# A change to a kernel

A Trainium2 kernel in raw Bass. Each change is traced through the code before it is run; then its result is given, and at the end why.

## The inputs

From the reference program:

~~~python
D_MODEL = 1024
BATCH = 1
SEQ = 1024
DEPTH = 1
CHUNK = 64
D_MIX = D_MODEL
D_CONV = D_MIX // 2
CONV_GROUPS = 8
CONV_WIDTH = 31
HEAD_DIM = 64
N_HEADS = (D_MIX - D_CONV) // HEAD_DIM
N_KV = 2
GROUP = N_HEADS // N_KV
WINDOW = 128
WINDOW_CHUNKS = WINDOW // CHUNK
IN_COLS = 2 * D_CONV + N_HEADS * HEAD_DIM + 2 * N_KV * HEAD_DIM
N_EXPERTS = 32
TOP_K = 4
D_FF = D_MODEL
SWIGLU_LIMIT = 7.0
SWIGLU_ALPHA = 1.702
EXPERT_BLOCK = 128
EPS = 1e-5
kernel_name = "hybrid_conformer_swa_sink_moe_block"
_drawn_inputs = setup_inputs
def setup_inputs(seed: int = 0) -> dict:
    key = jax.random.key(seed)
    ks = jax.random.split(key, 20)
    f32 = jnp.float32
    nrm = lambda k, shape, s: jax.random.normal(k, shape, f32) * s
    return {
        "x": nrm(ks[0], (BATCH, SEQ, D_MODEL), 1.0),
        "norm1_g": 1.0 + nrm(ks[1], (D_MODEL,), 0.02),
        "w_in": nrm(ks[2], (D_MODEL, IN_COLS), D_MODEL ** -0.5),
        "conv_w": nrm(ks[3], (CONV_WIDTH, D_CONV), CONV_WIDTH ** -0.5),
        "conv_b": nrm(ks[4], (D_CONV,), 0.02),
        "conv_ln_g": 1.0 + nrm(ks[5], (D_CONV,), 0.02),
        "conv_ln_b": nrm(ks[6], (D_CONV,), 0.02),
        "q_norm_g": 1.0 + nrm(ks[7], (HEAD_DIM,), 0.02),
        "k_norm_g": 1.0 + nrm(ks[8], (HEAD_DIM,), 0.02),
        "sinks": nrm(ks[9], (N_HEADS,), 1.0),
        "w_out": nrm(ks[10], (D_MIX, D_MODEL), D_MIX ** -0.5),
        "norm2_g": 1.0 + nrm(ks[11], (D_MODEL,), 0.02),
        "router_w": nrm(ks[12], (D_MODEL, N_EXPERTS), D_MODEL ** -0.5),
        "router_b": nrm(ks[13], (N_EXPERTS,), 0.01),
        "w1": nrm(ks[14], (N_EXPERTS, D_MODEL, 2 * D_FF), D_MODEL ** -0.5),
        "b1": nrm(ks[15], (N_EXPERTS, 2 * D_FF), 0.02),
        "w2": nrm(ks[16], (N_EXPERTS, D_FF, D_MODEL), D_FF ** -0.5),
        "b2": nrm(ks[17], (N_EXPERTS, D_MODEL), 0.02),
    }
def setup_inputs(seed=0):
    import zlib
    import numpy as np
    out = dict(_drawn_inputs(seed))
    spreads = {}
    factors = {'q_norm_g': 6.055, 'k_norm_g': 3.577, 'sinks': 4.121, 'b1': 5.498, 'b2': 6.289}
    for name, (base, spread) in spreads.items():
        noise = np.random.default_rng([zlib.crc32(name.encode()), seed]).standard_normal(out[name].shape)
        drawn = base * np.exp(spread * noise) if base else spread * noise
        out[name] = __import__('jax').numpy.asarray(drawn.astype(out[name].dtype))
    for name, factor in factors.items():
        out[name] = (out[name] * factor).astype(out[name].dtype)
    return out
~~~

## The kernel

This version passes the check below. Parts that the changes do not touch are left out, as marked.

~~~python
from contextlib import ExitStack
import numpy as np
import concourse.bass as bass
from concourse import mybir
P = 128
SEQ, D = 1024, 1024
NT = SEQ // P
KD = D // P
D_CONV, WIDTH = 512, 31
CT = D_CONV // P
PAD = WIDTH - 1
HD, NH, NKV = 64, 8, 2
GROUP = NH // NKV
QKV = NH * HD + 2 * NKV * HD
CHUNK = 64
WIN = 3 * CHUNK
NE, TOPK, FF = 32, 4, 1024
MT = FF // P
SLOTS = 256
WIDTHS = [128, 136, 144, 152, 176, 192, 256]
TQ = 64
QMAX = NE + SEQ * TOPK // SLOTS
ROW = D + NE
# ... lines 24 to 29 stand in the diff
    ALU, ACT, AX = mybir.AluOpType, mybir.ActivationFunctionType, mybir.AxisListType
    ds = bass.ds
    x2 = x.rearrange("b s d -> (b s) d")
# ... lines 33 to 36 left out
    with ExitStack() as ctx:
        ctx.enter_context(nc.allow_non_contiguous_dma(reason="small constants"))
        def sb(name, shape, dt=f32):
            return ctx.enter_context(nc.sbuf_tensor(name, shape, dt))
# ... lines 41 to 58 left out
        g1 = part(120, 2, SLOTS)
        sg = part(122, 2, SLOTS)
# ... lines 61 to 72 left out
        qT = part(7.5, GROUP, P)
        S = part(9.5, NH, WIN)
# ... lines 75 to 94 left out
        kT = part(176.5, CHUNK + SEQ)
# ... lines 96 to 101 left out
        ones_f = sb("ones_f", [P, P])
# ... lines 103 to 109 left out
        qcol = sb("qcol", [P, 1])
# ... lines 111 to 139 left out
        rkd = sb("rkd", [P, NT, NE])
        rank = sb("rank", [P, NT, NE])
        cum = sb("cum", [P, 2, 16 + NE])
# ... lines 143 to 157 stand in the diff
        idxf = sb("idxf", [P, 2])
        spots = sb("spots", [P, 2, 4])
        idx_q = sb("idx_q", [P, 8], i32)
        copies = sb("copies", [P, P])
        quad = sb("quad", [P, 4])
        quad_id = sb("quad_id", [P, 1])
        lnv = sb("lnv", [P, 2, NT // 2])
        lnr = sb("lnr", [P, 2, NT // 2])
        b1c = sb("b1c", [P, 2 * MT])
# ... lines 167 to 169 left out
        bank = [ctx.enter_context(nc.psum_tensor(f"bank{b}", [P, HALF], f32)) for b in range(8)]
# ... lines 171 to 176 left out
        b2_in, ident_ready, consts = sem("b2_in"), sem("ident_ready"), sem("consts")
# ... lines 178 to 183 left out
        qt_mm, qt_ev, s_mm, s_ev = sem("qt_mm"), sem("qt_ev"), sem("s_mm"), sem("s_ev")
        m_ready, e_ready, p_ready = sem("m_ready"), sem("e_ready"), sem("p_ready")
        pt_mm, pt_ev, o_mm, o_ev = sem("pt_mm"), sem("pt_ev"), sem("o_mm"), sem("o_ev")
# ... lines 187 to 197 left out
        rank_mm, diag_ready, tab_mm, tab_ready = (sem(n) for n in ("rank_mm", "diag_ready", "tab_mm", "tab_ready"))
        w1_in = [sem(f"w1_in{c}") for c in range(2)]
        w2_in = [sem(f"w2_in{c}") for c in range(2)]
        oh_ready, idx_mm, idx_ready = sem("oh_ready"), sem("idx_mm"), sem("idx_ready")
        gath_in = [sem(f"gath_in{h}") for h in range(2)]
        first_tok_ready = sem("first_tok_ready")
        quad_in, gate_in, g2_in, spots_ready, spread_mm, idx_q_ready = (sem(n) for n in (
            "quad_in", "gate_in", "g2_in", "spots_ready", "spread_mm", "idx_q_ready"))
        xt_mm, xt_ev, cur_ready = sem("xt_mm"), sem("xt_ev"), sem("cur_ready")
        hid_mm, hid_free, g1_ready, sg_ready, sg_free, act_ready = (sem(n) for n in (
            "hid_mm", "hid_free", "g1_ready", "sg_ready", "sg_free", "act_ready"))
        y_mm, yT_ev, yt_mm, yt_ev = sem("y_mm"), sem("yT_ev"), sem("yt_mm"), sem("yt_ev")
        added = [sem(f"added{i}") for i in range(2)]
        pool_past = sem("pool_past")
        dve_own, act_own, pool_own, dve_loop = sem("dve_own"), sem("act_own"), sem("pool_own"), sem("dve_loop")
# ... lines 213 to 236 left out
        def load_b2(sp, e):
            src = b2[e:e + 1, :] if isinstance(e, int) else b2[ds(e, 1), :]
            sp.dma_start(b2_rows, src.to_broadcast([P, D])).then_inc(b2_in, 16)
        @block.sync
        def _(sp):
# ... lines 242 to 262 left out
            for g in range(NKV):
                lo = D_CONV + g * GROUP * HD
                sp.dma_start(w_o[g * HD:(g + 1) * HD, CT:KD, :],
                             w_out[lo:lo + GROUP * HD, :].rearrange("(j p) n -> p j n", p=HD)).then_inc(wo_in, 16)
            sp.wait_ge(conv_done, 2)
            sp.dma_start(g2_row, norm2_g.rearrange("(o n) -> o n", o=1).to_broadcast([P, D])).then_inc(g2_in, 16)
            for t in range(NT):
# ... lines 270 to 272 left out
                if t == 3:
                    sp.wait_ge(pt_ev, 3 * NT)
# ... lines 275 to 286 left out
                sp.wait_ge(gath_in[h], 16)
            for c in range(2):
# ... lines 289 to 295 stand in the diff
                    sp.wait_ge(hid_mm, q * MT + (4 * c + 4 - MT))
                    load_w1(sp, c, e)
# ... lines 298 to 308 left out
        def gather_first(pool):
            pool.wait_ge(idx_ready, 1)
            pool.sem_inc(pool_past, 1)
# ... lines 312 to 315 left out
        def gather_gates(pool):
            for h in range(2):
                pool.indirect_dma_start(out=gsel[:, h, :], out_offset=None, in_=gates_d,
                                        in_offset=bass.IndirectOffsetOnAxis(ap=idx_next[:, h:h + 1], axis=0)
                                        ).then_inc(gate_in, 16)
        def gather_quads(pool, n):
            pool.wait_ge(idx_q_ready, n)
            pool.sem_inc(pool_past, 1)
# ... lines 324 to 327 left out
        def add_rows(pool, h, rows):
            n = rows.shape[0]
            pool.indirect_dma_start(out=out2, out_offset=bass.IndirectOffsetOnAxis(ap=idx_cur[0:n, h:h + 1], axis=0),
                                    in_=rows, in_offset=None, compute_op=ALU.add).then_inc(added[h], 16)
        @block.gpsimd
        def _(pool):
            own = [0]
            def link(ins):
                own[0] += 1
                ins.then_inc(pool_own, 1)
                pool.wait_ge(pool_own, own[0])
# ... lines 339 to 345 left out
            pool.sem_inc(ident_ready, 1)
# ... lines 347 to 367 left out
            pool.sem_inc(consts, 1)
            def glu(i):
                pool.wait_ge(glu_ev, 2 * (i + 1))
                c, h = divmod(i, 2)
                pool.tensor_tensor(zT[:, c, PAD + h * HALF:PAD + (h + 1) * HALF], sigb[:, i % 2, :],
                                   valb[:, i % 2, :], ALU.mult).then_inc(z_ready, 1)
# ... lines 374 to 400 left out
            link(pool.memset(zeros, 0.0))
            for i in range(2):
# ... lines 403 to 414 stand in the diff
                    pool.wait_ge(added[i], q * 16 + 16)
                pool.sem_inc(pool_past, 1)
                add_rows(pool, 0, ytok[:, 0, :])
                with pool.If(over < 1):
# ... lines 419 to 421 left out
            for i in range(2):
                pool.wait_ge(added[i], n_pass * 16 + 16)
            pool.wait_ge(gate_in, n_pass * 32 + 32)
# ... lines 425 to 434 stand in the diff
            def take_y(b):
                a.wait_ge(yt_mm, q2 + b + 1)
                if b == 0:
                    a.wait_ge(cur_ready, q + 1)
                    for i in range(2):
                        a.wait_ge(added[i], q * 16 + 16)
                lo = b * HALF
                a.activation(ytok[:, 0, lo:lo + HALF], bank[4 + b][:], ACT.Copy, scale=gate_cur[:, 0:1])
                a.activation(ytok[:, 1, lo:lo + HALF], bank[7][:], ACT.Copy, scale=gate_cur[:, 1:2]
                             ).then_inc(yt_ev, 1)
            def take_rows(b):
                a.wait_ge(yt_mm, q2 + b + 1)
                a.sem_inc(y_mm, KD // 2)
                if b == 0:
                    a.wait_ge(cur_ready, q + 1)
                    for i in range(2):
                        a.wait_ge(added[i], q * 16 + 16)
                a.activation(ytok[:, 0, b * HALF:(b + 1) * HALF], bank[4 + b][:], ACT.Copy,
# ... lines 453 to 461 stand in the diff
                take_yT(6)
                take_yT(7)
                take_y(1)
        @block.scalar
        def _(a):
            own = [0]
            def link(ins):
                own[0] += 1
                ins.then_inc(act_own, 1)
                a.wait_ge(act_own, own[0])
            def rows(v, n):
                return v.rearrange("(r c) -> r c", r=n)
            small = [(rows_b1, b1.rearrange("e (m c) -> (e m) c", c=P).rearrange("(g r) c -> r g c", r=P)),
                     (rw[:], router_w.rearrange("(k p) e -> p k e", p=P)),
                     (sink[:], rows(sinks, 1).to_broadcast([P, NH])),
                     (rb[:], rows(router_b, 1).to_broadcast([P, NE]))]
# ... lines 478 to 499 left out
            def take_gate(i, src):
                if i >= 2:
                    a.wait_ge(z_ready, i - 1)
                a.activation(sigb[:, i % 2, :], src[:], ACT.Sigmoid).then_inc(glu_ev, 1)
            def take_val(i, src):
                a.activation(valb[:, i % 2, :], src[:], ACT.Copy).then_inc(glu_ev, 1)
            def tap_zero(i):
                c, h = divmod(i, 2)
                a.wait_ge(z_ready, i + 1)
                a.activation(cT[:, c, h * HALF:(h + 1) * HALF], zT[:, c, h * HALF:(h + 1) * HALF], ACT.Identity,
                             scale=col(CW + c * WIDTH), bias=col(CB + c)).then_inc(first_tap, 1)
# ... lines 511 to 526 left out
            def take_qT(s):
                a.wait_ge(qt_mm, s + 1)
                a.activation(qT, bank[6][:].rearrange("p (j q) -> p j q", j=GROUP), ACT.Copy, scale=col(QG))
                a.activation(kT[:, CHUNK + s * P:CHUNK + (s + 1) * P], bank[7][:, 0:P], ACT.Copy, scale=col(KG)
                             ).then_inc(qt_ev, 1)
            def take_scores(s):
                if s == 0:
                    a.wait_ge(s_clear, 1)
# ... lines 535 to 542 stand in the diff
                    a.activation(S[CHUNK:P, 2 * b:2 * b + 2, CHUNK:], src[CHUNK:P, :, CHUNK:], ACT.Copy,
                                 scale=HD ** -0.5).then_inc(s_ev, 1)
            def exps(s):
# ... lines 546 to 552 left out
            def normalize(s):
                a.wait_ge(e_ready, s + 1)
                a.wait_ge(rden_ready, s + 1)
                for h in range(NH):
                    p_ = prob[:, h, CHUNK:]
                    last = a.activation(p_, p_, ACT.Copy, scale=rden[:, h:h + 1])
                last.then_inc(p_ready, 1)
            def take_PT(s):
                for g in range(NKV):
                    a.wait_ge(pt_mm, 3 * s + g + 1)
                    a.activation(PTc[:, g * GROUP:(g + 1) * GROUP, :],
                                 bank[g][:].rearrange("p (j q) -> p j q", j=GROUP), ACT.Copy).then_inc(pt_ev, 1)
                a.wait_ge(pt_mm, 3 * s + 3)
                a.activation(PTp, bank[older_bank(s)][:].rearrange("p (j q) -> p j q", j=NH), ACT.Copy
                             ).then_inc(pt_ev, 1)
            def take_o(s):
                a.wait_ge(o_mm, s + 1)
                a.activation(aT[:, :, s * P:(s + 1) * P], bank[o_bank(s)][:].rearrange("p (j q) -> p j q", j=GROUP), ACT.Copy
                             ).then_inc(o_ev, 1)
# ... lines 572 to 577 left out
            def swish(h):
                for c in range(CT):
                    a.wait_ge(cn_done, CT * h + c + 1)
                    src = cT[:, c, h * HALF:(h + 1) * HALF]
                    a.activation(src, src, ACT.Silu, bias=col(LB + c), scale=col(LG + c)).then_inc(mix_ready, 1)
# ... lines 583 to 663 left out
            for i in range(4):
                a.wait_ge(xt_mm, i + 1)
                for k in (2 * i, 2 * i + 1):
                    last = a.activation(xT[:, k, :], bank[6 + i % 2][:, (k % 2) * SLOTS:(k % 2 + 1) * SLOTS], ACT.Copy)
# ... lines 668 to 674 stand in the diff
        OWN = 32
        def take_codes(v):
            return v.tensor_copy(idf[:], bank[6][:, 0:4])
        def take_idx(v, dst):
            codes = idf[:].rearrange("p (h c) -> p c h", c=2)
            return v.scalar_tensor_tensor(dst, codes[:, 0], float(P), codes[:, 1], ALU.mult, ALU.add)
        def dve_pass(v, q, e, e_next, prep, one_hots):
            q8 = v.snap(q * 8)
            q32 = v.snap(q * OWN)
            own = [0]
            def link(ins):
                own[0] += 1
                ins.then_inc(dve_loop, 1)
                v.wait_ge(dve_loop, q32 + own[0])
            link(v.tensor_copy(b1c[:], b1T[:, ds(e * (2 * MT), 2 * MT)]))
            def hidden_a(m):
                r = m % 2
                if m >= 2:
                    v.wait_ge(act_ready, q8 + (m - 1))
                v.wait_ge(hid_mm, q8 + m + 1)
                v.tensor_scalar(g1[:, r, :], bank[r][:, 0:SLOTS], b1c[:, m:m + 1], LIMIT, ALU.add, ALU.min
                                ).then_inc(g1_ready, 1)
                v.tensor_scalar(l1[:, r, :], bank[r][:, SLOTS:], b1c[:, MT + m:MT + m + 1], LIMIT + 1.0,
                                ALU.add, ALU.min).then_inc(hid_free, 1)
            def hidden_b(m):
                r = m % 2
                v.wait_ge(sg_ready, q8 + m + 1)
                own[0] += 1
                v.tensor_tensor(tt[:, r, :], g1[:, r, :], sg[:, r, :], ALU.mult).then_inc(dve_loop, 1)
                v.wait_ge(dve_loop, q32 + own[0])
# ... lines 705 to 710 stand in the diff
                if m < MT - 1:
# ... lines 712 to 737 stand in the diff
                ins = v.transpose(xT[:, :, g * 32:(g + 1) * 32], gath_q[:, g, :].rearrange("p (k r) -> p k r", k=KD))
                if g % 2 == 1:
                    ins.then_inc(xt_ev, 1)
            v.sem_inc(dve_loop, OWN - own[0])
            v.wait_ge(b2_in, q * 16 + 16)
            for b in range(2):
                v.wait_ge(yt_ev, q * 2 + b + 1)
                for h in range(2):
                    y = ytok[:, h, b * HALF:(b + 1) * HALF]
                    last = v.scalar_tensor_tensor(y, b2_rows[:, b * HALF:(b + 1) * HALF], gate_cur[:, h:h + 1], y,
                                                  ALU.mult, ALU.add)
            last.then_inc(y_ready, 1)
        @block.vector
        def _(v):
            own = [0]
            def link(ins):
                own[0] += 1
                ins.then_inc(dve_own, 1)
                v.wait_ge(dve_own, own[0])
# ... lines 757 to 759 left out
            def norm_x(t):
                v.wait_ge(xrs, t + 1)
                v.tensor_scalar(xin[:, t, :], xin[:, t, :], rs[:, 0, t:t + 1], None, ALU.mult).then_inc(u_ready, 1)
            def take_uT(g):
                h, k = divmod(g, KD)
                v.wait_ge(ut_mm, g + 1)
                v.tensor_scalar(uT[:, k, h * HALF:(h + 1) * HALF], bank[7][:], col(G1 + k), None, ALU.mult
# ... lines 767 to 776 left out
            link(v.tensor_reduce(fold[:], ident[:].rearrange("p (g e) -> p e g", g=4), AX.X, ALU.add))
            v.tensor_copy(copies[:].rearrange("p (q e) -> p q e", q=4), fold[:].unsqueeze(1).to_broadcast([P, 4, NE])
                          ).then_inc(fold_ready, 1)
# ... lines 780 to 785 stand in the diff
            v.wait_ge(b1_mm, 1)
            link(v.tensor_copy(b1T[:], bank[5][:]))
            b1v = b1T[:].rearrange("p (e s) -> p e s", e=NE)
            v.tensor_scalar_add(b1v[:, :, MT:], b1v[:, :, MT:], 1.0).then_inc(b1_done, 1)
# ... lines 790 to 796 left out
            def tap(c, lo, hi, j):
# ... lines 798 to 802 left out
                if c == CT - 1 and j == WIDTH - 1:
                    v.sem_inc(conv_done, 1)
# ... lines 805 to 809 left out
            def norm_qk(s, blocks):
# ... lines 811 to 821 left out
                v.tensor_tensor(qn[:, GROUP], qs[:, HALF:HALF + P].rearrange("p (g d) -> p g d", g=NKV),
                                r[:, NH:10].unsqueeze(2).to_broadcast([P, NKV, HD]), ALU.mult).then_inc(qn_ready, 1)
            def softmax_a(s):
                v.wait_ge(s_ev, 4 * s + 4)
# ... lines 826 to 838 left out
            def deviation(h):
                v.wait_ge(var_mm, h + 1)
                v.tensor_scalar_add(lnv[:, h, :], bank[4][:, 0:NT // 2], EPS).then_inc(lvar, 1)
            def rescale(h):
                v.wait_ge(ln_mm, h + 1)
                v.wait_ge(cen_done, CT * (h + 1))
                for c in range(CT):
                    t_ = cT[:, c, h * HALF:(h + 1) * HALF]
                    v.tensor_tensor(t_, t_, bank[4][:], ALU.mult).then_inc(cn_done, 1)
            some_taps(16, EARLY)
            norm_qk(0, EARLY)
            for s in ATTN:
# ... lines 851 to 860 stand in the diff
                    some_taps(4, blocks)
                if s >= 1:
# ... lines 863 to 874 left out
            def residual(t, sides=(0, 1)):
# ... lines 876 to 878 left out
                for b in sides:
                    v.wait_ge(wo_mm, 2 * t + b + 1)
                    v.tensor_tensor(hb[:, t % 4, b * HALF:(b + 1) * HALF], bank[mixed_bank(t) + b][:],
                                    xh[:, t % 2, b * HALF:(b + 1) * HALF], ALU.add).then_inc(h_ready if b else h_half, 1)
# ... lines 883 to 893 left out
            def route(t):
# ... lines 895 to 911 left out
                v.tensor_scalar(vrow[:, t % 2, D:ROW], gg[:], gs[:, 2:3], None, ALU.mult).then_inc(gate_ready, 1)
# ... lines 913 to 932 left out
            link(v.scalar_tensor_tensor(rka[:, :, 0], tokid[:], nE[:, 0:1], pos_mm[:, :, 0], ALU.add, ALU.subtract))
            link(v.tensor_tensor(rkd[:, :, 0], pos_mm[:, :, 0], rka[:, :, 0], ALU.subtract))
            link(v.tensor_tensor(rkd[:, :, 0], rkd[:, :, 0], Mf[:, :, 0], ALU.mult))
            link(v.tensor_tensor(r8[:], rka[:, :, 0], rkd[:, :, 0], ALU.add))
            def prep(ranks, base):
                return v.tensor_scalar(r8[:], ranks, base, None, ALU.subtract)
            def one_hots():
                for t in range(NT):
                    last = v.tensor_scalar(onehot[:, t, :], iota_s[:], r8[:, t:t + 1], None, ALU.is_equal)
                last.then_inc(oh_ready, 1)
            one_hots()
            v.tensor_copy(pos[:], pos_mm)
# ... lines 945 to 951 stand in the diff
            for i in range(5):
                k = 1 << i
                link(v.tensor_tensor(cum[:, (i + 1) % 2, 16:], cum[:, i % 2, 16:], cum[:, i % 2, 16 - k:16 + NE - k],
                                     ALU.add))
            last_pass = cum[:, 1, 16:]
            link(v.tensor_scalar(tb[:, 0, :], last_pass, qcol[:], None, ALU.is_le))
            link(v.tensor_tensor(tb[:, 1, :], tb[:, 0, :], last_pass, ALU.mult))
            v.tensor_reduce(tc[:, 0:1], tb[:, 0, :], AX.X, ALU.add)
            link(v.tensor_reduce(tc[:, 1:2], tb[:, 1, :], AX.X, ALU.max))
            link(v.tensor_scalar(tb[:, 0, :], iota_e[:], tc[:, 0:1], None, ALU.is_equal))
            link(v.tensor_tensor(tb[:, 1, :], tb[:, 0, :], nE[:], ALU.mult))
            v.tensor_reduce(tc[:, 2:3], tb[:, 1, :], AX.X, ALU.add)
            link(v.tensor_tensor(tc[:, 3:4], qcol[:], tc[:, 1:2], ALU.subtract))
            link(v.tensor_scalar_mul(tc[:, 3:4], tc[:, 3:4], float(SLOTS)))
            link(v.tensor_tensor(tc[:, 4:5], tc[:, 2:3], tc[:, 3:4], ALU.subtract))
            link(v.tensor_scalar(tb[:, 0, 0:len(WIDTHS) - 1], limits[:], tc[:, 4:5], None, ALU.is_lt))
            link(v.tensor_reduce(tc[:, 5:6], tb[:, 0, 0:len(WIDTHS) - 1], AX.X, ALU.add))
# ... lines 969 to 975 stand in the diff
            link(v.tensor_scalar(t1(AT), t1(VALID), -float(TQ), float(TQ), ALU.mult, ALU.add))
            link(v.tensor_tensor(t1(TIER), t1(TIER), t1(AT), ALU.add))
            v.tensor_scalar(diag[:, 0:TQ], of_pass, t1(TIER), None, ALU.mult).then_inc(diag_ready, 1)
            v.wait_ge(tab_mm, 1)
            link(v.tensor_copy(hits, bank[1][:, 0:TQ]))
            link(v.tensor_scalar(circ, hits, hits[:, 0:1], None, ALU.subtract))
            link(v.tensor_scalar(keys, circ, 0.0, float(len(WIDTHS)), ALU.is_lt, ALU.mult))
            link(v.tensor_tensor(circ, circ, keys, ALU.add))
            link(v.scalar_tensor_tensor(keys, circ, float(TQ), iota_q[:], ALU.mult, ALU.add))
            link(v.tensor_tensor(circ, keys, of_pass, ALU.mult))
            link(v.tensor_reduce(t1(OWN_KEY), circ, AX.X, ALU.add))
            link(v.tensor_scalar(circ, keys, t1(OWN_KEY), None, ALU.is_lt))
# ... lines 988 to 1008 stand in the diff
            link(v.tensor_tensor(rka[:], rka[:], nE[:].unsqueeze(1).to_broadcast([P, NT, NE]), ALU.add))
            link(v.tensor_tensor(rkd[:], pos[:], rka[:], ALU.subtract))
            link(v.tensor_tensor(rkd[:], rkd[:], Mf[:], ALU.mult))
            link(v.tensor_tensor(rank[:], rka[:], rkd[:], ALU.add))
# ... lines 1013 to 1019 stand in the diff
                dve_pass(v, q, e, e_next, prep, one_hots)
        def pe_pass(pe, q, n, slots_to_tokens):
            mm = pe.matmul
            q2, q4, q8 = pe.snap(q * 2), pe.snap(q * 4 + 4), pe.snap(q * 8)
            q16, q32 = pe.snap(q * 16 + 16), pe.snap(q * 32 + 32)
            for m in range(MT):
                if m % 4 == 0:
                    pe.wait_ge(w1_in[m // 4], q32)
                pe.wait_ge(hid_free, q8 + m + 1)
                for side in range(2):
                    lo = side * FF + m * P
                    for k in range(KD):
                        if m == 0 and side == 0 and k == 0:
                            pe.wait_ge(xt_ev, q4)
                        last = mm(bank[m % 2][:, side * SLOTS:side * SLOTS + n],
# ... lines 1035 to 1043 stand in the diff
            def down(d, ms):
                if 0 in ms:
                    if d % 4 == 0:
                        pe.wait_ge(w2_in[d // 4], q16)
                    pe.wait_ge(yT_ev, q8 + d + 1)
                for m in ms:
                    if d == 0 or (d == 1 and m == MT - 1):
                        pe.wait_ge(act_ready, q8 + m + 1)
                    last = mm(bank[2 + d % 2][:, 0:n],
                              w2_sb[:, m, d * P:(d + 1) * P], act[:, m, 0:n],
                              start=m == 0, stop=m == MT - 1)
                if MT - 1 in ms:
                    last.then_inc(y_mm, 1)
            def trans_y(d):
                pe.wait_ge(yT_ev, q8 + d + 3)
# ... lines 1059 to 1067 left out
            def down_rows(b, ms):
# ... lines 1069 to 1071 left out
                for m in ms:
                    if b == 0:
                        pe.wait_ge(act_ready, q8 + m + 1)
# ... lines 1075 to 1094 left out
        def _(pe):
            mm = pe.matmul
# ... lines 1097 to 1130 left out
                gated(i, 1, bank[2 * i + 1])
                gated(i, 0, bank[2 * i]).then_inc(glu_mm, 1)
            pe.wait_ge(wcv_in[1], 32)
# ... lines 1134 to 1140 stand in the diff
                gated(unit_of(s), 0, bank[7]).then_inc(val_mm, 1)
            def proj_q(s):
                if s == 0:
# ... lines 1144 to 1147 left out
                for k in range(KD):
                    last = mm(bank[4][:], uT[:, k, s * P:(s + 1) * P], w_qkv[:, k, 0:HALF], start=k == 0,
                              stop=k == KD - 1)
                last.then_inc(q_mm, 1)
            def proj_kv(s):
# ... lines 1153 to 1157 left out
                for k in range(KD):
                    last = mm(bank[5][:, 0:2 * P], uT[:, k, s * P:(s + 1) * P], w_qkv[:, k, HALF:QKV], start=k == 0,
                              stop=k == KD - 1)
                last.then_inc(kv_mm, 1)
            def trans_q(s):
# ... lines 1163 to 1166 left out
                for j in range(GROUP):
# ... lines 1168 to 1170 left out
                pe.transpose(bank[7][:, 0:P], flat[:, GROUP, :], ident[:]).then_inc(qt_mm, 1)
            def scores(s):
# ... lines 1173 to 1188 stand in the diff
                    for j in range(GROUP):
                        last = pe.transpose(bank[g][:, j * P:(j + 1) * P], prob[:, g * GROUP + j, P:2 * P], ident[:])
# ... lines 1191 to 1199 left out
            def weigh_v(s):
                pe.wait_ge(pt_ev, 3 * s + 3)
                for g in range(NKV):
                    o = bank[o_bank(s)][g * HD:(g + 1) * HD, :]
                    last = mm(o, vv[:, s, g * HD:(g + 1) * HD], PTc[:, g * GROUP:(g + 1) * GROUP, :],
# ... lines 1205 to 1210 left out
            def out_half(t, part_, sides=(0, 1), ins=range(CT)):
                if part_ == 0:
                    if t == 0:
                        pe.wait_ge(wo_in, 48)
                        pe.wait_ge(qt_ev, NT)
                        pe.wait_ge(o_ev, 1)
                    if t == 1:
                        pe.wait_ge(s_ev, 4 * NT)
                        pe.wait_ge(o_ev, 2)
                    if t == 2:
                        pe.wait_ge(pt_ev, 3 * NT)
                        pe.wait_ge(o_ev, NT)
                    if t >= 3:
                        pe.wait_ge(h_ready, t - 1)
                for b in sides:
                    for i in ins:
                        src = (aT if part_ == 0 else cT)[:, i, t * P:(t + 1) * P]
                        k = i + (CT if part_ == 0 else 0)
                        last = mm(bank[mixed_bank(t) + b][:], src, w_o[:, k, b * HALF:(b + 1) * HALF],
                                  start=part_ == 0 and i == 0, stop=part_ == 1 and i == CT - 1)
                    if part_ == 1 and CT - 1 in ins:
                        last.then_inc(wo_mm, 1)
            def mean_sum(h, lo, hi):
                if lo == 0:
                    pe.wait_ge(kv_ev, NT)
                    pe.wait_ge(consts, 1)
# ... lines 1237 to 1254 left out
            def spread(h):
                pe.wait_ge(lrs, h + 1)
                for t in range(NT // 2):
                    last = pe.transpose(bank[4][:, t * P:(t + 1) * P], lnr[:, h, t:t + 1].to_broadcast([P, P]), ident[:])
# ... lines 1259 to 1261 left out
            for s in ATTN:
# ... lines 1263 to 1271 left out
                if s + 1 < NT:
                    proj_q(s + 1)
# ... lines 1274 to 1282 stand in the diff
                if unit_of(s) is not None:
                    val_unit(s)
# ... lines 1285 to 1289 left out
            def fold_logits(u):
                pe.wait_ge(lt_ev, u + 1)
                mm(bank[6][:, P:P + NE], lgT[:], fold[:], start=True, stop=True).then_inc(lg_mm, 1)
            def turn_rows(u, sides=(0, 1)):
                if u == 0:
                    pe.wait_ge(cn_done, 2 * CT)
                if u == 1:
                    pe.wait_ge(o_ev, NT)
# ... lines 1298 to 1359 left out
            def slots_to_tokens(n):
# ... lines 1361 to 1365 left out
                last.then_inc(idx_mm, 1)
            slots_to_tokens(1)
            pe.wait_ge(diag_ready, 1)
            mm(bank[1][:, 0:TQ], ones_f[:], diag[:, 0:TQ], start=True, stop=True).then_inc(tab_mm, 1)
# ... lines 1370 to 1377 left out
            for h in range(2):
                pe.wait_ge(first_tok_ready, h + 1)
# ... lines 1380 to 1396 stand in the diff
                        pe_pass(pe, q, n, slots_to_tokens)
# ... lines 1398 to 1407 stand in the diff
def kernel(**inputs):
    import concourse.bacc as bacc
# ... lines 1410 to 1420 left out
~~~

## The check

Each version is built for the chip and then run in the instruction-level simulator with its race detector on. The run must end, and the outputs must be finite and agree with the reference within bounds. A version can fail by a data race, a semaphore race, a deadlock, NaN or inf, wrong values, a read of memory that it has not written, or a refusal by the build. The simulator fills memory that was never written with NaN and refuses most reads of bytes that still belong to an earlier tile.

## Change 1, to the kernel above

~~~diff
--- before.py
+++ after.py
@@ -24,6 +24,7 @@
 LIMIT, ALPHA, EPS = 7.0, 1.702, 1e-5
 NEG = -1.0e30
 HALF = 512
+BANK_PAIRS = ((0, 2), (1, 3))
 def hybrid_block(nc, x, norm1_g, w_in, conv_w, conv_b, conv_ln_g, conv_ln_b, q_norm_g, k_norm_g, sinks,
                  w_out, norm2_g, router_w, router_b, w1, b1, w2, b2, out):
     f32, bf16, i32, u32 = mybir.dt.float32, mybir.dt.bfloat16, mybir.dt.int32, mybir.dt.uint32
@@ -143,15 +144,16 @@
         tb = sb("tb", [P, 3, NE])
         tc = sb("tc", [P, 16])
         limits = sb("limits", [P, len(WIDTHS) - 1])
-        diag = sb("diag", [P, 5 * TQ + 4])
+        diag = sb("diag", [P, 4 * TQ + 4])
         iota_q = sb("iota_q", [P, TQ])
         trow = sb("trow", [P, 3, TQ])
-        tabI = sb("tabI", [P, 4 * TQ + 4], i32)
+        tabI = sb("tabI", [P, 3 * TQ + 4], i32)
         baseB = sb("baseB", [P, 64])
         r8 = sb("r8", [P, NT])
         idf = sb("idf", [P, 4])
         idx_next = sb("idx_next", [P, 2], i32)
         first_rows = sb("first_rows", [2, 2], i32)
+        idx_pass = sb("idx_pass", [P, 2], i32)
         idx_cur = sb("idx_cur", [P, 2], i32)
         gate_cur = sb("gate_cur", [P, 2])
         gsel = sb("gsel", [P, 2, NE])
@@ -289,7 +291,7 @@
                 load_w2(sp, c, 0)
             load_b2(sp, 0)
             sp.wait_ge(tab_ready, 1)
-            n_pass = sp.value_load(tabI[0:1, 4 * TQ:4 * TQ + 1], min_val=NE, max_val=QMAX)
+            n_pass = sp.value_load(tabI[0:1, 3 * TQ:3 * TQ + 1], min_val=NE, max_val=QMAX)
             with sp.Fori(1, n_pass) as q:
                 e = sp.value_load(tabI[0:1, ds(q, 1)], min_val=0, max_val=NE - 1)
                 for c in range(2):
@@ -403,12 +405,13 @@
                 pool.indirect_dma_start(out=out2, out_offset=bass.IndirectOffsetOnAxis(ap=first_rows[:, i:i + 1], axis=0),
                                         in_=zeros, in_offset=None, compute_op=ALU.add).then_inc(added[i], 16)
             pool.wait_ge(tab_ready, 1)
-            n_pass = pool.value_load(tabI[0:1, 4 * TQ:4 * TQ + 1], min_val=NE, max_val=QMAX)
+            n_pass = pool.value_load(tabI[0:1, 3 * TQ:3 * TQ + 1], min_val=NE, max_val=QMAX)
             with pool.Fori(0, n_pass) as q:
                 over = pool.value_load(tabI[0:1, ds(q + TQ, 1)])
-                pool.wait_ge(cur_ready, q + 1)
                 pool.wait_ge(xt_ev, q * 4 + 4)
                 gather_quads(pool, q + 1)
+                pool.wait_ge(cur_ready, q + 1)
+                pool.sem_inc(pool_past, 1)
                 gather_gates(pool)
                 pool.wait_ge(y_ready, q + 1)
                 for i in range(2):
@@ -425,10 +428,11 @@
         def act_pass(a, q, over):
             q8 = a.snap(q * 8)
             q2 = a.snap(q * 2)
-            for m in range(MT):
-                a.wait_ge(g1_ready, q8 + m + 1)
-                a.wait_ge(sg_free, q8 + m + 1)
-                a.activation(sg[:, m % 2, :], g1[:, m % 2, :], ACT.Sigmoid, scale=ALPHA).then_inc(sg_ready, 1)
+            def sigmoids():
+                for m in range(MT):
+                    a.wait_ge(g1_ready, q8 + m + 1)
+                    a.wait_ge(sg_free, q8 + m + 1)
+                    a.activation(sg[:, m % 2, :], g1[:, m % 2, :], ACT.Sigmoid, scale=ALPHA).then_inc(sg_ready, 1)
             def take_yT(d):
                 a.wait_ge(y_mm, q8 + d + 1)
                 a.activation(yT[:, d, :], bank[2 + d % 2][:, 0:SLOTS], ACT.Copy).then_inc(yT_ev, 1)
@@ -453,9 +457,11 @@
                              scale=gate_cur[:, 0:1]).then_inc(yt_ev, 1)
                 a.sem_inc(yT_ev, KD // 2)
             with a.If(over < 1):
+                sigmoids()
                 take_rows(0)
                 take_rows(1)
             with a.Else():
+                sigmoids()
                 for d in range(6):
                     take_yT(d)
                 take_y(0)
@@ -535,8 +541,8 @@
                 else:
                     a.wait_ge(e_ready, s)
                 lo = CHUNK if s == 0 else 0
-                for b in range(4):
-                    a.wait_ge(s_mm, 4 * s + b + 1)
+                for n, b in enumerate(BANK_PAIRS[0] + BANK_PAIRS[1]):
+                    a.wait_ge(s_mm, 4 * s + n + 1)
                     src = bank[b][:, 0:2 * WIN].rearrange("p (h w) -> p h w", h=2)
                     a.activation(S[0:CHUNK, 2 * b:2 * b + 2, lo:2 * CHUNK], src[0:CHUNK, :, lo:2 * CHUNK], ACT.Copy,
                                  scale=HD ** -0.5)
@@ -668,7 +674,7 @@
                 last.then_inc(xt_ev, 1)
             a.sem_inc(yT_ev, 2)
             a.wait_ge(tab_ready, 1)
-            n_pass = a.value_load(tabI[0:1, 4 * TQ:4 * TQ + 1], min_val=NE, max_val=QMAX)
+            n_pass = a.value_load(tabI[0:1, 3 * TQ:3 * TQ + 1], min_val=NE, max_val=QMAX)
             with a.Fori(0, n_pass) as q:
                 over = a.value_load(tabI[0:1, ds(q + 64, 1)])
                 act_pass(a, q, over)
@@ -705,6 +711,8 @@
                 v.sem_inc(sg_free, 1)
                 v.scalar_tensor_tensor(act[:, m, :], l1[:, r, :], 1.0 - LIMIT, tt[:, r, :], ALU.max, ALU.mult
                                        ).then_inc(act_ready, 1)
+            link(prep(rank[:, :, ds(e_next, 1)].rearrange("p t o -> p (t o)"), baseB[:, ds(q + 1, 1)]))
+            one_hots()
             hidden_a(0)
             for m in range(1, MT):
                 hidden_a(m)
@@ -712,26 +720,25 @@
                     hidden_b(m - 1)
                 if m == MT - 2:
                     hidden_b(m)
-                if m == 1:
-                    link(prep(rank[:, :, ds(e_next, 1)].rearrange("p t o -> p (t o)"), baseB[:, ds(q + 1, 1)]))
-                    one_hots()
+                if m == 2:
+                    v.wait_ge(idx_mm, q + 2)
+                    link(take_codes(v))
+                    link(take_idx(v, idxf[:]))
+                    link(v.tensor_copy(idx_pass[:], idx_next[:]))
+                    v.tensor_copy(idx_next[:], idxf[:]).then_inc(idx_ready, 1)
+                    v.tensor_tensor(spots[:], idxf[:].unsqueeze(2).to_broadcast([P, 2, 4]),
+                                    quad[:].unsqueeze(1).to_broadcast([P, 2, 4]), ALU.mult).then_inc(spots_ready, 1)
                 if m == 3:
+                    v.wait_ge(spread_mm, q + 1)
+                    v.tensor_scalar(idx_q[:], bank[6][:, 16:24], 4.0, quad_id[:], ALU.mult, ALU.add
+                                    ).then_inc(idx_q_ready, 1)
+                if m == 4:
                     for i in range(2):
                         v.wait_ge(added[i], q * 16 + 16)
                     v.wait_ge(gate_in, q * 32 + 32)
-                    v.tensor_copy(idx_cur[:], idx_next[:])
+                    v.tensor_copy(idx_cur[:], idx_pass[:])
                     link(v.tensor_copy(gate_cur[:], gsel[:, :, ds(e, 1)].rearrange("p h o -> p (h o)")))
                     v.sem_inc(cur_ready, 1)
-                    v.wait_ge(idx_mm, q + 2)
-                    link(take_codes(v))
-                    link(take_idx(v, idxf[:]))
-                    v.tensor_copy(idx_next[:], idxf[:]).then_inc(idx_ready, 1)
-                    v.tensor_tensor(spots[:], idxf[:].unsqueeze(2).to_broadcast([P, 2, 4]),
-                                    quad[:].unsqueeze(1).to_broadcast([P, 2, 4]), ALU.mult).then_inc(spots_ready, 1)
-                if m == 5:
-                    v.wait_ge(spread_mm, q + 1)
-                    v.tensor_scalar(idx_q[:], bank[6][:, 16:24], 4.0, quad_id[:], ALU.mult, ALU.add
-                                    ).then_inc(idx_q_ready, 1)
             hidden_b(MT - 1)
             v.wait_ge(quad_in, q * 128 + 128)
             for g in range(8):
@@ -780,6 +787,10 @@
             link(v.tensor_reduce(quad[:], ident[:].rearrange("p (g e) -> p g e", g=4), AX.X, ALU.add))
             link(v.scalar_tensor_tensor(quad_id[:], quad[:, 2:3], 2.0, quad[:, 1:2], ALU.mult, ALU.add))
             link(v.scalar_tensor_tensor(quad_id[:], quad[:, 3:4], 3.0, quad_id[:], ALU.mult, ALU.add))
+            v.memset(cum[:], 0.0)
+            v.memset(diag[:, 4 * TQ:], 0.0)
+            v.wait_ge(consts, 1)
+            link(v.tensor_scalar(tc[:, 10:11], qcol[:], float(TQ), 1000.0, ALU.is_ge, ALU.mult))
             v.wait_ge(small_in, 16 * N_SMALL)
             for k in range(KD):
                 v.tensor_scalar(rw[:, k, :], rw[:, k, :], col(G2 + k), None, ALU.mult)
@@ -851,10 +862,11 @@
                 blocks = min(EARLY + s, UNITS)
                 if s < NT - 1:
                     some_taps(2.5, max(blocks - 1, EARLY))
+                if s == NT - 1:
+                    deviation(0)
                 if s >= 1:
                     softmax_a(s - 1)
                 if s == NT - 1:
-                    deviation(0)
                     some_taps(2, blocks)
                     rescale(0)
                 else:
@@ -945,7 +957,6 @@
             v.wait_ge(idx_mm, 1)
             link(take_codes(v))
             take_idx(v, idx_next[:]).then_inc(idx_ready, 1)
-            link(v.memset(cum[:], 0.0))
             link(v.tensor_scalar(tb[:, 0, :], nE[:], float(SLOTS), 1.0, ALU.is_gt, ALU.add))
             link(v.scalar_tensor_tensor(tb[:, 1, :], nE[:], 2.0 * SLOTS, tb[:, 0, :], ALU.is_gt, ALU.add))
             link(v.scalar_tensor_tensor(cum[:, 0, 16:], nE[:], 3.0 * SLOTS, tb[:, 1, :], ALU.is_gt, ALU.add))
@@ -969,7 +980,7 @@
             link(v.tensor_scalar_min(tc[:, 0:1], tc[:, 0:1], float(NE - 1)))
             of_pass = ident[:, 0:TQ]
             keys, circ, hits = trow[:, 0, :], trow[:, 1, :], trow[:, 2, :]
-            EXPERT, BASE, TIER, VALID, OWN_KEY, AT, RUN, PAST, WRAP = 0, 3, 5, 6, 7, 8, 9, 10, 11
+            EXPERT, BASE, TIER, VALID, OWN_KEY, AT, RUN, PAST, WRAP, PACK = 0, 3, 5, 6, 7, 8, 9, 10, 11, 12
             def t1(c):
                 return tc[:, c:c + 1]
             link(v.tensor_scalar(t1(VALID), qcol[:], last_pass[:, NE - 1:NE], None, ALU.is_lt))
@@ -988,21 +999,20 @@
             link(v.tensor_reduce(t1(AT), circ, AX.X, ALU.add))
             link(v.tensor_scalar(circ, hits, t1(TIER), None, ALU.is_equal))
             link(v.tensor_reduce(t1(RUN), circ, AX.X, ALU.add))
-            link(v.memset(diag[:, 5 * TQ:], 0.0))
-            link(v.tensor_scalar(diag[:, 5 * TQ:5 * TQ + 1], t1(TIER), hits[:, 0:1], None, ALU.is_lt))
-            link(v.scalar_tensor_tensor(t1(WRAP), diag[:, 5 * TQ:5 * TQ + 1], float(len(WIDTHS)), t1(TIER), ALU.mult,
+            link(v.tensor_scalar(diag[:, 4 * TQ:4 * TQ + 1], t1(TIER), hits[:, 0:1], None, ALU.is_lt))
+            link(v.scalar_tensor_tensor(t1(WRAP), diag[:, 4 * TQ:4 * TQ + 1], float(len(WIDTHS)), t1(TIER), ALU.mult,
                                         ALU.add))
-            link(v.tensor_scalar(t1(PAST), qcol[:], float(TQ), 1000.0, ALU.is_ge, ALU.mult))
+            link(v.scalar_tensor_tensor(t1(PACK), t1(WRAP), float(P), t1(RUN), ALU.mult, ALU.add))
             link(v.tensor_tensor(t1(AT), t1(AT), t1(PAST), ALU.add))
             link(v.tensor_scalar(circ, iota_q[:], t1(AT), None, ALU.is_equal))
-            for i, c in enumerate((EXPERT, TIER, RUN, WRAP, BASE)):
+            for i, c in enumerate((EXPERT, TIER, PACK, BASE)):
                 last = v.tensor_scalar(diag[:, i * TQ:(i + 1) * TQ], circ, t1(c), None, ALU.mult)
             last.then_inc(diag_ready, 1)
             v.wait_ge(tab_mm, 2)
-            v.tensor_copy(tabI[:, 0:4 * TQ], bank[1][:, 0:4 * TQ])
-            v.tensor_copy(baseB[:], bank[1][:, 4 * TQ:5 * TQ])
-            v.tensor_scalar(tabI[:, 4 * TQ + 1:4 * TQ + 2], bank[1][:, 5 * TQ:5 * TQ + 1], 0.0, 1.0, ALU.is_gt, ALU.add)
-            v.tensor_copy(tabI[:, 4 * TQ:4 * TQ + 1], last_pass[:, NE - 1:NE]).then_inc(tab_ready, 1)
+            v.tensor_copy(tabI[:, 0:3 * TQ], bank[1][:, 0:3 * TQ])
+            v.tensor_copy(baseB[:], bank[1][:, 3 * TQ:4 * TQ])
+            v.tensor_scalar(tabI[:, 3 * TQ + 1:3 * TQ + 2], bank[1][:, 4 * TQ:4 * TQ + 1], 0.0, 1.0, ALU.is_gt, ALU.add)
+            v.tensor_copy(tabI[:, 3 * TQ:3 * TQ + 1], last_pass[:, NE - 1:NE]).then_inc(tab_ready, 1)
             v.sem_inc(hid_free, 2)
             v.sem_inc(sg_free, 2)
             link(v.tensor_tensor(rka[:], tokid[:].unsqueeze(2).to_broadcast([P, NT, NE]), pos[:], ALU.subtract))
@@ -1013,7 +1023,7 @@
             for i in range(4):
                 v.wait_ge(h_out[i], 16 * (NT // 4))
             v.wait_ge(tab_ready, 1)
-            n_pass = v.value_load(tabI[0:1, 4 * TQ:4 * TQ + 1], min_val=NE, max_val=QMAX)
+            n_pass = v.value_load(tabI[0:1, 3 * TQ:3 * TQ + 1], min_val=NE, max_val=QMAX)
             with v.Fori(0, n_pass) as q:
                 e = v.value_load(tabI[0:1, ds(q, 1)])
                 e_next = v.value_load(tabI[0:1, ds(q + 1, 1)])
@@ -1035,9 +1045,9 @@
                                   w1_sb[:, k, lo:lo + P], xT[:, k, 0:n],
                                   start=k == 0, stop=k == KD - 1)
                 last.then_inc(hid_mm, 1)
-                if m == 2:
+                if m == 1:
                     slots_to_tokens(q + 2)
-                if m == 4:
+                if m == 3:
                     pe.wait_ge(spots_ready, q + 1)
                     mm(bank[6][:, 16:24], copies[:], spots[:].rearrange("p h g -> p (h g)"), start=True,
                        stop=True).then_inc(spread_mm, 1)
@@ -1134,7 +1144,7 @@
             def gate_unit(s):
                 pe.wait_ge(glu_ev, 2 * unit_of(s))
                 if s >= 1:
-                    pe.wait_ge(s_ev, 4 * (s - 1) + 3)
+                    pe.wait_ge(s_ev, 4 * (s - 1) + 2)
                 gated(unit_of(s), 1, bank[2]).then_inc(gate_mm, 1)
             def val_unit(s):
                 pe.wait_ge(qt_ev, s + 1)
@@ -1173,16 +1183,19 @@
                 pe.wait_ge(qt_ev, s + 1)
                 if s == 0:
                     pe.wait_ge(glu_ev, 2 * EARLY + 1)
-                for b in range(4):
-                    if s >= 1 and b < 3:
-                        pe.wait_ge(pt_ev, 3 * (s - 1) + b + 1)
-                    if s >= 1 and b == 3:
-                        pe.wait_ge(o_ev, s)
-                    for h in (2 * b, 2 * b + 1):
-                        g, j = divmod(h, GROUP)
-                        last = mm(bank[b][:, (h % 2) * WIN:(h % 2 + 1) * WIN], qT[g * HD:(g + 1) * HD, j, :],
-                                  kT[g * HD:(g + 1) * HD, s * P:s * P + WIN], start=True, stop=True)
-                    last.then_inc(s_mm, 1)
+                for pair in BANK_PAIRS:
+                    if s >= 1:
+                        if pair == BANK_PAIRS[0]:
+                            pe.wait_ge(pt_ev, 3 * s)
+                        else:
+                            pe.wait_ge(o_ev, s)
+                    for i in range(2):
+                        for b in pair:
+                            g, j = divmod(2 * b + i, GROUP)
+                            last = mm(bank[b][:, i * WIN:(i + 1) * WIN], qT[g * HD:(g + 1) * HD, j, :],
+                                      kT[g * HD:(g + 1) * HD, s * P:s * P + WIN], start=True, stop=True)
+                            if i == 1:
+                                last.then_inc(s_mm, 1)
             def trans_p(s):
                 pe.wait_ge(p_ready, s + 1)
                 for g in range(NKV):
@@ -1274,9 +1287,8 @@
                 if s == NT - 2:
                     mean_sum(0, 0, CT)
                 if s == NT - 1:
-                    out_half(0, 0, (0,))
                     spread(0)
-                    out_half(0, 0, (1,))
+                    out_half(0, 0)
                     mean_sum(1, 0, CT - 1)
                 if s >= 1:
                     trans_p(s - 1)
@@ -1380,17 +1392,17 @@
                 for i in range(2):
                     first_x(i, h)
             pe.wait_ge(diag_ready, 2)
-            mm(bank[1][:, 0:5 * TQ + 4], ones_f[:], diag[:], start=True, stop=True).then_inc(tab_mm, 1)
+            mm(bank[1][:, 0:4 * TQ + 4], ones_f[:], diag[:], start=True, stop=True).then_inc(tab_mm, 1)
             for h in range(2):
                 first_x(2, h)
             pe.wait_ge(tab_ready, 1)
-            n_laps = pe.value_load(tabI[0:1, 4 * TQ + 1:4 * TQ + 2], min_val=1, max_val=2)
+            n_laps = pe.value_load(tabI[0:1, 3 * TQ + 1:3 * TQ + 2], min_val=1, max_val=2)
             for h in range(2):
                 first_x(3, h)
             done = pe.alloc_register("passes_done")
             pe.reg_mov(done, 0)
             with pe.Fori(0, n_laps) as lap:
-                lap8 = pe.snap(lap * len(WIDTHS))
+                lap_base = pe.snap(lap * (len(WIDTHS) * P))
                 def passes(length, n):
                     with pe.Fori(0, length):
                         q = pe.snap(done, min_val=0, max_val=QMAX - 1)
@@ -1398,10 +1410,10 @@
                         pe.reg_add(done, done, 1)
                 for i, n in enumerate(WIDTHS):
                     first = pe.snap(done, min_val=0, max_val=QMAX)
-                    tier = pe.value_load(tabI[0:1, ds(first + 3 * TQ, 1)])
-                    tier = pe.snap(tier - lap8)
-                    with pe.If(tier < i + 1):
-                        length = pe.value_load(tabI[0:1, ds(first + 2 * TQ, 1)], min_val=1, max_val=QMAX)
+                    entry = pe.value_load(tabI[0:1, ds(first + 2 * TQ, 1)])
+                    entry = pe.snap(entry - lap_base)
+                    with pe.If(entry < (i + 1) * P):
+                        length = pe.snap(entry - i * P, min_val=1, max_val=QMAX)
                         passes(length, n)
 _INS = ["x", "norm1_g", "w_in", "conv_w", "conv_b", "conv_ln_g", "conv_ln_b", "q_norm_g", "k_norm_g", "sinks",
         "w_out", "norm2_g", "router_w", "router_b", "w1", "b1", "w2", "b2"]
~~~

### Trace

1. The diff, in order.
 - `BANK_PAIRS` is added.
 - `diag` and `tabI` lose 64 columns each; `idx_pass` is new.
 - SP, Pool, ACT, DVE and PE read `n_pass` at column 192 of `tabI`, and `n_laps` moves to 193.
 - Pool waits `xt_ev`, gathers quads, then waits `cur_ready` and gathers gates.
 - ACT's sigmoids move inside both branches of the `If`.
 - Scores use banks 0,2,1,3; `gate_unit` waits for two `s_ev` instead of three.
 - In `dve_pass` one-hots go first, the index block moves to m==2, `idx_q` to m==3, `idx_cur`/`gate_cur` to m==4.
 - `cum`, the `diag` tail and `tc[:,10]` are set early.
 - `deviation(0)` goes before `softmax_a`; `spread(0)` before `out_half`.
 - PACK replaces RUN and WRAP; PE index matmuls move to m==1 and m==3.

2. Scores. Bank b holds heads 2b and 2b+1, so banks 0,1 use rows 0-63 of `qT` and banks 2,3 rows 64-127. Does interleaving place two row tiles in one bank? The order is bank 0, 2, 0, 2, then 1, 3, 1, 3, so neighbours on different row tiles are in different banks. The second `start=True` in a bank clears bits but not data, as the Trainium skill's PSUM page states, and its 192 columns are disjoint from the first.

3. Score counts. `s_mm` rises for 0,2,1,3, and ACT waits `4 * s + n + 1` with `b` in that same order. For s=1, the old waits were `pt_ev` 1,2,3 for banks 0,1,2 and `o_ev` 1 for bank 3. Now banks 0,2 wait `pt_ev` 3, and banks 1,3 follow that wait plus `o_ev` 1; each old wait is covered. Bank 2 is evacuated second, hence `4 * (s - 1) + 2` is the matching count for `gate_unit`.

4. Layer-norm motion. `deviation(0)` waits `var_mm` 1 before `softmax_a(6)`. Could the variance matmul need ACT work behind `exps(6)`? The ACT order and variance lines are left out, so no cycle can be shown. `spread(0)` before both sides of `out_half` adds no wait, and the evacuation through `lrs` is still required.

5. Early constants. `cum` and the `diag` tail are dedicated tensors. `tc` column 10 is not touched by the printed writes to columns 0-9, 11 and 12. `wait_ge(consts, 1)` stands before the read of `qcol`; the Pool lines that fill `qcol` are left out.

6. Table. 4*64+4 = 260 `diag` columns fit a bank's 512; four segments and the tail are all written. Outputs are expert 0-63, tier 64-127, PACK 128-191, base from bank columns 192-255, lap flag at bank column 256. `over` still reads q+64. `tabI` has 196 columns, so 192 and 193 fit.

7. PACK is WRAP*128+RUN. A valid tier 3 with RUN 5 gives 389: not below 384 at i=2, below 512 at i=3, length 5. In lap 1, WRAP 9 with RUN 4 is 1156; minus 896 is 260, which i=2 takes with length 4. At `first == n_pass` the invalid tier is at least 64, so PACK is at least 8192 and no branch enters. RUN is at most 48, below 128, so the packing is unambiguous.

8. `dve_pass` for liveness, q=0. DVE raises `oh_ready` before `hidden_a(0)`. PE does m=0, m=1, then `slots_to_tokens(2)`. DVE at m=2 waits `idx_mm` 2, already issued, and raises `spots_ready`. PE does m=3 and spreads; DVE at m=3 then raises `idx_q_ready`. Pool gathers quads without needing `cur_ready`. DVE at m=4 needs `added` 16 and `gate_in` 32, both owed by earlier work, then raises `cur_ready`. No cycle appears. The visible links total about 14 of 32.

9. `onehot` and bank 6. DVE rewrites `onehot` at the start of pass q+1; in pass q it waited `idx_mm` q+2, so PE has finished reading. DVE's read of bank 6 for `idx_q` precedes the next `oh_ready` on the same queue, though the lines of `slots_to_tokens` that would wait for it are left out.

10. `idx_cur` and `gate_cur`. The old row list is saved by `link(v.tensor_copy(idx_pass[:], idx_next[:]))` before `idx_next` changes. At m==4 `added` guards `idx_cur`, and the linked read of `gsel` precedes `cur_ready`, so Pool's new gather cannot overwrite `gsel` early.

11. `idx_next` itself. `gather_gates` uses `ap=idx_next[:, h:h + 1]`. In pass q it is issued after `cur_ready` q+1, so it sees the new indices. Who holds the next overwrite? Before, m==3 did `v.wait_ge(gate_in, q * 32 + 32)` and then `v.tensor_copy(idx_next[:], idxf[:])`. Now the overwrite is at m==2 and that wait is at m==4.

12. Search for another edge, pass 0 into pass 1. After `cur_ready` 1 Pool issues the gates, raising `gate_in` to 64. DVE then waits `quad_in` 128, but the quads are issued before the gates on Pool. It waits `b2_in` and `yt_ev`; ACT's `added` wait in pass 0 is 16, from the zero adds. In pass 1, up to m==2, DVE waits `hid_mm`, `act_ready`, `sg_ready` and `idx_mm` 3, produced by PE, ACT and DVE. `added` 32 and `gate_in` 64 come only at m==4. `pool_past` has no printed waiter, and its count changed with no waiter changed.

13. So the gates' index reads in pass 0 and DVE's write of `idx_next` in pass 1 have no printed order. The Trainium skill's DMA page makes the full completion count the order a kernel has, and that count is checked two steps late. In time the gather likely ends long before, so values would survive; the fault is the missing edge.

14. Remaining: both branches of ACT's `If` call `sigmoids()` once, so `sg_ready` counts stand. Space shrinks by about 500 bytes per partition.

15. Weighing: tables, scores and liveness hold on the printed lines. The one unclosed access is the overwrite of `idx_next` before `gate_in`. A detector that follows semaphores should report it in the expert loop; one that ignores index reads, or judges by elapsed time, would let the version through. The forecast is a data race.

Verdict before the run: it fails with a data race (chance of passing: 40 in 100).

### Result

The version failed with a data race.

~~~text
RaceCondition: Single-core race (core 0)
WRITE(idx_next) without proper synchronization with prior op READ(idx_next) that updates gate_in to 16, but this WRITE only waited on gate_in >= 0.
Prior Instruction I-407 :  PL DMACopy out=[dt.float32@gsel_set:[[64, 128], [1, 32]]] in=[dt.float32@token_gates_set:[[32, 1024], [1, 32]], dt.int32@idx_next_set:[[2, 128], [1, 1]], R[Pool_last_index_405]] queue=qPoolDynamic mode=Copy oob_is_err=True cce_op=AluOpType.bypass single_packet=False ant_dge_precooked=False  update:S[gate_in]+=16
Current Instruction I-2835 : DVE TensorCopy wait:S[dve_loop]>=R[DVE_tmp_2832] out=[dt.int32@idx_next_set:[[2, 128], [1, 2]]] in=[dt.float32@idxf_set:[[2, 128], [1, 2]]]  update:S[idx_ready]++1
~~~

## Trying a fix

Steps 11 and 13 name it. I-2835 is the m==2 `idx_next` copy, having waited only for `gate_in` 0; I-407 raises `gate_in` to 16, so it is the first gather of `gather_gates`, ahead of the expert loop. The `gate_in` wait must precede that copy, as before the change.

~~~diff
--- before.py
+++ after.py
@@ -726,4 +726,5 @@
                     link(take_idx(v, idxf[:]))
                     link(v.tensor_copy(idx_pass[:], idx_next[:]))
+                    v.wait_ge(gate_in, q * 32 + 32)
                     v.tensor_copy(idx_next[:], idxf[:]).then_inc(idx_ready, 1)
                     v.tensor_tensor(spots[:], idxf[:].unsqueeze(2).to_broadcast([P, 2, 4]),
@@ -736,5 +737,4 @@
                     for i in range(2):
                         v.wait_ge(added[i], q * 16 + 16)
-                    v.wait_ge(gate_in, q * 32 + 32)
                     v.tensor_copy(idx_cur[:], idx_pass[:])
                     link(v.tensor_copy(gate_cur[:], gsel[:, :, ds(e, 1)].rearrange("p h o -> p (h o)")))
~~~

At m==2 of pass q, `gate_in` q*32+32 covers every gather already issued from `idx_next`. The next gather follows `cur_ready` q+1, raised at m==4, so it can neither race the wait nor be needed by it; no cycle appears. The same wait still precedes the `gsel` read. Tensor sizes and `dve_loop` links stay. The remaining risk is a second fault in a later pass or in left-out lines of the index path, which the early stop could have hidden. Chance of passing: 85 in 100.

The patched version passed the check.

The run confirms that the order holds in the simulator; the patched version was not run on a chip. The patch cures the fault: both index reads complete before `idx_next` changes. It moves one wait, so DVE now waits for the gathers at `m == 2` instead of `m == 4`. The read of `gsel` at `m == 4` needs the same count and still comes after that wait. The words "every gather" before the run go too far: of the printed gathers, `gate_in` counts those of `gather_gates`, and the gathers of `gather_first` stand in left-out lines.

## Why change 1 failed

The rule is that the full completion count orders a later access against a DMA, and its index tensor is one of the things it reads. The order by completion count comes from the Trainium skill's DMA page; that the gather reads its index tensor is seen in the message, which lists `idx_next` among the inputs of I-407. Before the change, `v.wait_ge(gate_in, q * 32 + 32)` stood ahead of the write in the same `m == 3` block. The order is missing on a chip too, so an index could be replaced before it is read; no run on a chip shows whether values go wrong.

The trace in hindsight. Steps 11 to 13 decided it. One statement is false, in step 1, and did not affect the verdict: PE does not read `n_pass` at column 192. Its only loop count loaded there is `n_laps`, at column 193, and its passes follow the table entries. The pair differs: the trace followed the gathers of pass 0 into the write of pass 1, while the message names a gather issued before the loop. Step 8 had noted the 32 owed by earlier work, but the search in step 12 did not test that pair; the missing wait is the same. The result settles the doubt whether the checker follows a gather's index read. The pass of the patched version closes, for the simulator, the doubts of steps 4, 5 and 9, which rested on left-out lines about ACT's order and the variance matmul, `qcol` and `slots_to_tokens`.

To carry over. When an overwrite moves earlier in a pass, list the waits that stood ahead of it, and for each one that guards a use of the overwritten bytes check that it, or another order, still stands before the write. The `added` wait guards `idx_cur` and could stay behind. An indirect DMA's index tensor counts as being read until the DMA's full completion count has been waited on, directly or through another ordered step.
